# A change to a kernel

A Trainium2 kernel in raw Bass. Each change is traced through the code before it is run; then its result is given, and at the end why.

## The inputs

From the reference program:

~~~python
D_MODEL = 2048
BATCH = 1
SEQ = 256
DEPTH = 1
DEC_BATCH = 8
DEC_SEQ = 1
PAST_LEN = 1024
PAGE_SIZE = 128
EPS = 1e-6
NEG_INF = -1e30
F32 = jnp.float32
POOL_WINDOWS = (2, 4, 8, 16)
POOL_GROUP = D_MODEL // 8
POOL_WIDTH = POOL_GROUP * len(POOL_WINDOWS)
POOL_HIST = max(POOL_WINDOWS) - 1
DIL_CONFIGS = ((128, 1), (512, 4), (2048, 16))
N_DIL = len(DIL_CONFIGS)
DIL_HEAD_DIM = 128
DIL_HEADS = D_MODEL // 256
DIL_WIDTH = DIL_HEADS * DIL_HEAD_DIM
DIL_BLOCK = 128
GLA_HEADS = 4
GLA_KEY_WIDTH = D_MODEL // 2
GLA_VAL_WIDTH = D_MODEL
GLA_DK = GLA_KEY_WIDTH // GLA_HEADS
GLA_DV = GLA_VAL_WIDTH // GLA_HEADS
GLA_RANK = 16
GLA_TAU = 16.0
GLA_CHUNK = 64
N_BRANCH = 3
COL_SIZES = (POOL_WIDTH,) + (DIL_WIDTH,) * (3 * N_DIL) + (GLA_KEY_WIDTH, GLA_KEY_WIDTH, GLA_VAL_WIDTH, GLA_VAL_WIDTH, GLA_RANK, N_BRANCH * D_MODEL)
N_IN = sum(COL_SIZES)
REL_BUCKETS = 32
REL_MAX_DIST = 2048
N_REL_HEADS = N_DIL * DIL_HEADS
MEM_LEN = 256
X_HEADS = 4
D_FF = 11 * D_MODEL // 4
~~~

The reference program's inputs, by name, type and shape:

~~~text
x_prompt: float32 [1, 256, 2048]
x_sample: float32 [8, 1, 2048]
state_pool: float32 [1, 8, 15, 1024]
cache_dil1_kv: float32 [1, 8, 128, 2, 8, 128]
cache_dil2_kv: float32 [1, 8, 512, 2, 8, 128]
cache_dil3_kv: float32 [1, 8, 1024, 2, 8, 128]
state_gla: float32 [1, 8, 4, 256, 512]
cache_mem_kv: float32 [1, 8, 256, 2, 4, 256]
state_ffn_conv: float32 [1, 8, 2, 11264]
mem_prompt: float32 [1, 256, 2048]
rel_bias: float32 [32, 24]
norm_mix_pre: float32 [1, 2048]
norm_mix_post: float32 [1, 2048]
w_in: float32 [1, 2048, 22544]
pool_w: float32 [1, 4, 256, 256]
pool_scale: float32 [1, 1024]
gla_w_a2: float32 [1, 16, 1024]
gla_b_a: float32 [1, 1024]
gla_norm: float32 [1, 2048]
w_br_pool: float32 [1, 1024, 2048]
w_br_dil: float32 [1, 1024, 2048]
w_br_gla: float32 [1, 2048, 2048]
w_mix_out: float32 [1, 2048, 2048]
norm_x_pre: float32 [1, 2048]
norm_x_post: float32 [1, 2048]
norm_mem: float32 [1, 2048]
w_xq: float32 [1, 2048, 1024]
w_xkv: float32 [1, 2048, 2048]
w_xo: float32 [1, 1024, 2048]
norm_ffn_pre: float32 [1, 2048]
norm_ffn_post: float32 [1, 2048]
w_up: float32 [1, 2048, 11264]
conv_w: float32 [1, 3, 11264]
conv_b: float32 [1, 11264]
w_down: float32 [1, 5632, 2048]
~~~

## The kernel

This version passes the check below. Parts that the changes do not touch are left out, as marked.

~~~python
from contextlib import ExitStack
import numpy as np
import concourse.bass as bass
from concourse import mybir
from concourse.alu_op_type import AluOpType as ALU
F32 = mybir.dt.float32
F32R = mybir.dt.float32r
ACT = mybir.ActivationFunctionType
AX = mybir.AxisListType
ds = bass.ds
P = 128
D = 2048
NP = 256
# ... lines 14 to 38 left out
PC_MIXPRE, PC_MIXPOST, PC_XPRE, PC_XPOST, PC_MEM, PC_FPRE, PC_FPOST = range(0, 112, 16)
PC_PSCALE, PC_BA, PC_GNORM, PC_CW, PC_CB = 112, 120, 128, 144, 408
# ... lines 41 to 51 left out
    def at(self, name, body=0):
        return self.sem, body * self.n + (self.n + self.names.index(name) + 1)
# ... lines 54 to 73 left out
    def before(self, b, i=0):
        return self.evac[b], i * self.outs.count(b) + (self.base[b] + 1)
def build(nc, A):
    with ExitStack() as ctx:
# ... lines 78 to 85 left out
        def at(name, shape, off, dt=F32):
            return nc.alloc_sbuf_tensor_at(name, shape, dtype=dt, offset=off, align_bytes=8)
        TB = T * 4
        W_RAW, W_HI, W_LO = (region(RING * SLOT * 4) for _ in range(3))
        R_HH, R_HL = (region(KB * TB) for _ in range(2))
        R_YH, R_YL = (region(FH * TB) for _ in range(2))
# ... lines 92 to 94 left out
        R_Z = region(21984)
# ... lines 96 to 122 left out
        g_qt = at("gla_q", [P, 2, NP], R_Z)
        g_kt = at("gla_k", [P, 2, NP], R_Z + 2048)
        g_kh = at("gla_k_to_end", [P, 2, NP], R_Z + 4096)
        g_vtok = at("gla_v_tokens", [P, 2, 512], R_Z + 6144)
        g_S = at("gla_state", [P, 2, 512], R_Z + 10240)
        g_at = at("gla_scores", [P, 2, P], R_Z + 14336)
        g_o = at("gla_o", [P, 4, T], R_Z + 15360)
        g_var = at("gla_var", [P, T], R_Z + 19584)
# ... lines 131 to 136 stand in the diff
        g_sq = at("gla_o_squared", [P, 4, T], R_Z + 6144)
        g_khtok = at("gla_k_tokens", [P, 2, NP], yt1 + 4224)
        g_sr = at("gla_silu_r", [P, 4, T], yt2)
        g_vs = at("gla_v_sample_tokens", [NS, 512], yt2 + 4224)
        g_Ss = [at(f"gla_state_sample{r}", [P, 2, 512], (R_X + 8448 if r < 2 else R_M) + 4096 * (r % 2))
# ... lines 142 to 211 left out
        bank = [ctx.enter_context(nc.psum_tensor(f"bank{b}", [P, 512], F32)) for b in range(8)]
# ... lines 213 to 234 left out
        PH_PU = Phase(book, 8, [0, 1, 2, 0, 1, 2, 0, 1], 1)
# ... lines 236 to 254 left out
        def steps(name, names):
            counted.append(Steps(sem(name), names))
            return counted[-1]
        A_SET = steps("scalar_setup", "sq0 sq2 root sx0 sx2 " + " ".join(f"hi{t}" for t in range(KB)))
        V_SET = steps("vector_setup", "sq1 var rstd sx1 par " + " ".join(f"lo{t}" for t in range(KB)) + " tz0 tz1 tz2 sb")
        P_SET = steps("tensor_setup", "par " + " ".join(f"x{t}" for t in range(KB)) + " tz0 tz1 tz2 sb")
        G_SET = steps("gpsimd_setup", "ident0 ident ones neg stat keep1 keep apart")
        A_PRE = steps("scalar_gate", "abs exp ln ea")
        V_PRE = steps("vector_gate", " ".join(f"z{t}" for t in range(8)) + " min scale "
# ... lines 264 to 273 stand in the diff
        V_GT = steps("vector_gla_tail", "qm " + " ".join(f"sn{b}_{t}" for b in range(NS) for t in range(2))
                     + " var rstd on osr yl0 yl1 yl2 yl3")
        P_GT = steps("tensor_gla_tail", " ".join(f"os{b}" for b in range(NS)) + " ot ssq")
        A_DIL = steps("scalar_dil", "kv0 kv1 e1 e0")
        V_DIL = steps("vector_dil", "b1_0 b0_0 qk0 b1_1 b0_1 m0 sc0 b1_2 b0_2 qk1 mx1 mx0 rc n1 n0")
        P_DIL = steps("tensor_dil", "s_0 kv0 qs0 s_1 s_2 kv1 qs1")
# ... lines 280 to 286 left out
        A_PO = steps("scalar_pool", "h0 d0 h1 d1 h2 d2 h3 d3 " + " ".join(f"y{t}" for t in range(8)))
        V_PO = steps("vector_pool", "pos cinv " + " ".join(
            (f"l{g - 1} ua{g - 1} ub{g - 1} " if g else "") + " ".join(f"w{g}_{k}" for k in range(g + 1))
            + f" f{g} dp{g} ds{g}" for g in range(4)) + " l3 ua3 ub3")
        P_PO = steps("tensor_pool", "h0 h1 o0 h2 o1 h3 o2 " + " ".join(f"w{t}" for t in range(7)) + " o3")
# ... lines 292 to 298 left out
        A_MM = steps("scalar_memory", "s0 s1 root x0 x1 " + " ".join(f"hi{t}" for t in range(KB)))
        V_MM = steps("vector_memory", "var rstd " + " ".join(f"lo{t}" for t in range(KB)))
        P_MM = steps("tensor_memory", " ".join(f"x{t}" for t in range(KB)))
        mem_in = sem("memory_loaded")
        x2_in = sem("x_loaded_again")
        V_OUT = {"mix": steps("vector_mix_out", "acc0 acc1 acc2"), "mix_end": steps("vector_mix_out_end", "acc0"),
                 "xo": steps("vector_xo", " ".join(f"acc{k}" for k in range(6))),
# ... lines 306 to 309 left out
        for n in range(3):
            tiles = range(KB)
            A_N.append(steps(f"scalar_norm{n}", "root" + (" " + " ".join(f"q{t}" for t in tiles) +
                " root2 " + " ".join(f"hi{t}" for t in tiles) if n < 2 else "")))
            lo = [" ".join(f"lo{4 * c + t}" for t in range(4)) for c in range(4)]
            V_N.append(steps(f"vector_norm{n}", "var rstd " + " ".join(
                f"yr{c} " + " ".join(f"x{4 * c + t}" for t in range(4)) for c in range(4)) + (
                f" var2 rstd2 t0 t1 {lo[0]} t2 {lo[1]} t3 {lo[2]} {lo[3]} zero" if n == 1 else
                " var2 rstd2 " + " ".join(f"t{c} {lo[c]}" for c in range(4)) + " zero" if n == 0 else "")))
            P_N.append(steps(f"tensor_norm{n}", "sum " + (" ".join(f"xt{t}" for t in tiles) + " " if n == 0 else "")
                             + (" ".join(f"s{t}" for t in tiles) if n < 2 else "")))
# ... lines 321 to 328 left out
        def x_names(pieces):
            return " ".join(f"{n}_{h}" for slot in X_ORDER for p, h in slot for n in pieces[p].split())
        P_X = steps("tensor_x", x_names(["sc qs", "pt sp0 sp1", "o sp2 sp3", "sct", "ps", "pv"]))
# ... lines 332 to 369 left out
        S_stored = sem("gla_state_stored")
# ... lines 371 to 375 left out
        def split_hi(act, p, j, i=0, ahead=RING):
# ... lines 377 to 379 left out
            nc.scalar.activation(w_hi[:, r, :], raw[:, r, :], ACT.Copy).then_inc(hi_ready, 1)
# ... lines 381 to 392 left out
        def product(pe, p, j, k, i, blocks, last=True, first=True, fresh=True, cols=T, each=None):
# ... lines 394 to 417 left out
        def wait_loop(pool, *waits):
            for s, value in waits:
                pool.wait_ge(s, value)
            pool.sem_inc(gpsimd_turns, 1)
# ... lines 422 to 432 left out
        def _(sp):
# ... lines 434 to 570 left out
        def _(pool):
# ... lines 572 to 586 left out
            pool.wait_ge(*V_SET.at("tz2"))
            pool.dma_start(d_toep[:, :, 0:383].rearrange("g h d -> h g d"), toep[:, :, 0:383]).then_inc(bias_stored, 16)
            pool.wait_ge(*V_SET.at("sb"))
            pool.dma_start(d_sbias[:, 0:SSEEN + 3], sbias_all[:, 0:SSEEN + 3]).then_inc(bias_stored, 16)
            pool.wait_ge(bias_stored, 32)
# ... lines 592 to 598 stand in the diff
                    for r in range(2):
# ... lines 600 to 606 stand in the diff
                return A[name][0, b][ds(h, 1)].rearrange("a (t p) v -> p (a t) v", p=P)
            def ss_load(h, q):
                r = q % 2
                if q < 2:
                    wait_loop(pool, P_GT.at(f"os{2 * q + 5}", h - 1), (vs_stored, h * 16 + 16))
# ... lines 612 to 618 left out
            def gla_tail(h):
                for q in range(2):
                    ss_load(h, q)
                for q in range(4):
                    wait_loop(pool, V_GT.at(f"sn{2 * q + 1}_1", h))
# ... lines 624 to 634 left out
            pool.wait_ge(S_stored, 4 * 16)
# ... lines 636 to 689 left out
            for h in range(1, 4):
                for half in range(2):
                    pool.wait_ge(*V_X.at(f"k{4 * half + 3}_{h - 1}"))
# ... lines 693 to 704 left out
        def _(act):
# ... lines 706 to 731 left out
            for m, x, n in ours:
                nc.scalar.activation(x, x, ACT.Copy, scale=stat[0:n, 9 + m:10 + m]).then_inc(A_SET(f"sx{m}"), 1)
            def first_hi(c):
                act.wait_ge(slot_loaded[c], 16)
                nc.scalar.activation(w_hi[:, c, :], raw[:, c, :], ACT.Copy).then_inc(hi_ready, 1)
            first_hi(0)
            act.wait_ge(*V_SET.at("par"))
            for t in range(KB):
                act.wait_ge(*P_SET.at(f"x{t}"))
                nc.scalar.activation(h_hi[:, t, :], bank[3 + t % 4][:, 0:T], ACT.Copy,
                                     scale=param(PC_MIXPRE, t)).then_inc(A_SET(f"hi{t}"), 1)
# ... lines 743 to 746 left out
            nc.scalar.activation(ga[:, :], bank[0][0:16, 0:T], ACT.Copy).then_inc(evac[0], 1)
# ... lines 748 to 751 left out
            nc.scalar.activation(gtmp[:, :, :], gtmp[:, :, :], ACT.Exp, scale=-1.0).then_inc(A_PRE("exp"), 1)
            act.wait_ge(*A_PRE.at("exp"))
            nc.scalar.activation(gtmp[:, :, :], gtmp[:, :, :], ACT.Ln, bias=1.0).then_inc(A_PRE("ln"), 1)
            act.wait_ge(*V_PRE.at("scan7"))
            nc.scalar.activation(la[:, :, NP:T], la[:, :, NP:T], ACT.Exp).then_inc(A_PRE("ea"), 1)
            act.wait_ge(*A_PRE.at("ea"))
            act.wait_ge(*G_PRE.at("at0"))
            act.wait_ge(bias_stored, 32)
            for g in range(3):
                diagonals = bass.AP(tensor=d_toep.tensor, offset=g * 8 * 384 + P - 1, ap=[[384, 8], [-1, P], [1, NP]])
# ... lines 762 to 778 stand in the diff
                    if 4 <= j < 8:
                        nc.scalar.activation(g_vT[:, j - 4, :], bank[p.outs[j]][:, 0:T], ACT.Copy)\
                            .then_inc(evac[p.outs[j]], 1)
                    if j >= 8:
                        if j == 8:
                            act.wait_ge(*V_GT.at("osr", h - 1))
                        nc.scalar.activation(g_sr[:, j - 8, :], bank[p.outs[j]][:, 0:T], ACT.Silu)\
                            .then_inc(evac[p.outs[j]], 1)
                    split_hi(act, p, j, h)
                    tail(j)
# ... lines 789 to 798 stand in the diff
                        if not isinstance(h, int):
# ... lines 800 to 810 stand in the diff
                if k < 5:
                    for b in TAIL_SEQS[k]:
                        act.wait_ge(ss_in[b // 2 % 2], h * 64 + (b // 4 * 32 + 32))
                        for t in range(2):
                            st = g_Ss[b % 4][:, t, :]
                            nc.scalar.activation(st, st, ACT.Copy, scale=la[:, ds(h * 2 + t, 1), NP + b])\
                                .then_inc(A_GT(f"sd{b}_{t}"), 1)
                if k == 5:
                    act.wait_ge(*P_GT.at("os7", h))
                    nc.scalar.activation(g_om[:, :], bank[5][0:NS, :], ACT.Copy).then_inc(A_GT("om"), 1)
                if k == 6:
                    act.wait_ge(*P_GT.at("ot", h))
                    nc.scalar.activation(g_o[:, :, NP:T], bank[5][:, 0:32].rearrange("p (v b) -> p v b", b=NS),
                                         ACT.Copy).then_inc(A_GT("os"), 1)
                    act.wait_ge(*A_GT.at("os", h))
                    act.wait_ge(S_stored, h * 16 + 16)
                    nc.scalar.activation(g_sq[:, :, :], g_o[:, :, :], ACT.Square).then_inc(A_GT("sq"), 1)
                if k == 7:
                    act.wait_ge(*V_GT.at("var", h))
                    nc.scalar.activation(g_var[:, :], g_var[:, :], ACT.Sqrt).then_inc(A_GT("root"), 1)
                if k == 8:
                    act.wait_ge(*V_GT.at("osr", h))
                    for v in range(4):
                        nc.scalar.activation(y_hi[:, ds(h * 4 + v, 1), :], g_o[:, v:v + 1, :], ACT.Copy,
                                             scale=param(PC_GNORM, h * 4 + v)).then_inc(A_GT(f"yh{v}"), 1)
            gla_head(0, lambda k: None)
            with act.Fori(1, 4) as h:
                gla_head(h, lambda k: gla_tail(k, h - 1))
            for j in range(3):
# ... lines 840 to 847 stand in the diff
            for k in range(3, 9):
                gla_tail(k, 3)
            with act.Fori(0, 4) as i:
                p = PH_GLA_B
# ... lines 852 to 865 left out
            def copy(out, in_):
                return nc.scalar.activation(out, in_, ACT.Copy)
            def dil_body(h, tail, first=False):
                p = PH_DIL
                for j in range(9):
# ... lines 871 to 885 left out
                    if j == 8:
                        for n, (sc, st, mx) in enumerate(((s1, 0, "mx1"), (s0, 1, "mx0"))):
                            act.wait_ge(*V_DIL.at(mx, h))
                            flat = sc[:, :, :].rearrange("p g k -> p (g k)")
                            nc.scalar.activation(flat, flat, ACT.Exp, bias=dst[:, st:st + 1],
# ... lines 891 to 946 left out
            for j in range(8):
# ... lines 948 to 954 left out
                ps, u = bank[PH_PU.outs[j]], u_ctx[:, j % 4, :]
                copy(u[:, UP:UP + NP], ps[:, 0:NP])
                copy(u[:, US + 15:US + 16 * NS:16], ps[:, NP:T]).then_inc(evac[PH_PU.outs[j]], 1)
# ... lines 958 to 965 left out
            def pool_scaled(k):
                if k != 4:
                    return
                for t in range(8):
# ... lines 970 to 973 left out
                    nc.scalar.activation(y_hi[:, t, :], bank[PH_PW.outs[t]][:, 0:T], ACT.Copy,
                                         scale=param(PC_PSCALE, t)).then_inc(A_PO(f"y{t}"), 1)
# ... lines 976 to 1061 left out
            def x_piece(p, h):
                if p == 0:
# ... lines 1064 to 1068 left out
                    for m in range(2):
                        nc.scalar.activation(xp[:, m, :], bank[3][:, m * NP:(m + 1) * NP], ACT.Exp, scale=1.0 / 16,
                                             bias=xst[:, 2 + m:3 + m], accum_out=xst[:, 4 + m:5 + m])\
                            .then_inc(A_X(f"e{m}_{h}"), 1)
# ... lines 1073 to 1122 left out
            for half, (up, up_e, down, down_e) in enumerate(PH_FFN):
                def conv(p, S, V, j, i, n):
                    kind, q = j % 2, j // 2
                    col = half * FH + kind * FT
                    if kind:
                        act.wait_ge(*p.saved(j - 1, i))
                        g = cg[:, q, :]
                        nc.scalar.activation(g, g, ACT.Gelu_apprx_tanh).then_inc(S(f"g{q}"), 1)
# ... lines 1131 to 1137 left out
                    nc.scalar.activation(c, bank[p.outs[j]][:, 0:T], ACT.Identity, scale=param(PC_CW + 176 + col, n),
                                         bias=param(PC_CB + col, n)).then_inc(S(f"c{j}"), 1)
                    copy(unew[:, ds(n + col, 1), :], bank[p.outs[j]][:, None, NP - 2:T]).then_inc(S(f"n{j}"), 1)
                    if kind:
                        act.wait_ge(*V.at(f"m{q}", i))
                        copy(y_hi[:, ds(n, 1), :], cv[:, q:q + 1, :]).then_inc(S(f"hi{q}"), 1)
# ... lines 1144 to 1149 left out
                def down_tile(p, S, k, i, n):
                    for r in range(2):
# ... lines 1152 to 1156 left out
                        if r and half == 1:
                            act.wait_ge(*p.saved(k, i))
                            act.wait_ge(*(V_OUT["down"].at(f"acc{k}", i - 1) if S == "down" else V_OUT["down"].at("acc0", 4)))
                            nc.scalar.activation(sqr[:, k:k + 1, :], merged[:, ds(n, 1), :], ACT.Square)\
                                .then_inc(A_OUT[S](f"sq{k}"), 1)
# ... lines 1162 to 1173 left out
        def _(pe):
# ... lines 1175 to 1198 left out
            at0 = 0
            for g in range(3):
                nc.tensor.matmul(bank[6][0:8, at0:at0 + DSLOTS[g]], relx[:, 8 * g:8 * g + 8],
                                 onehot[:, off + at0:off + at0 + DSLOTS[g]], start=True, stop=True)
                at0 += DSLOTS[g]
            for g in range(3):
                mm = nc.tensor.matmul(bank[6][0:8, SSEEN + g:SSEEN + g + 1], relx[:, 8 * g:8 * g + 8],
                                      onehot[:, off + SSEEN + g:off + SSEEN + g + 1], start=True, stop=True)
            mm.then_inc(P_SET("sb"), 1)
            def gla_head(h, tail):
                p = PH_GLA
                for j in range(12):
# ... lines 1211 to 1217 stand in the diff
                        mm.then_inc(P_GLA("t_kh"), 1)
                    if j == 5:
                        pe.wait_ge(*p.saved(3, h))
# ... lines 1221 to 1232 stand in the diff
                            mm.then_inc(P_GLA(f"t_v{m}"), 1)
                        pe.wait_ge(*V_GT.at("var", h - 1))
                        for v in range(4):
                            mm = turn(bank[5][0:NS, v * P:v * P + P], g_vT[:, v, NP:T], P)
                        mm.then_inc(P_GLA("t_vs"), 1)
                    def intra(m, name):
                        for v in range(4):
# ... lines 1240 to 1258 stand in the diff
                        pe.wait_ge(*G_GLA.at("mask", h))
                        intra(0, "o0a")
                        update(0, "u0")
                    if j == 10:
# ... lines 1263 to 1275 stand in the diff
                        pe.wait_ge(*V_GT.at(f"sn{b}_1", h))
                        if b == 0:
                            pe.wait_ge(*A_GLA.at("o1", h))
                        for t in range(2):
# ... lines 1280 to 1311 left out
            def y_ready(n):
                return V_GT.at("yl3", 2) if n < 12 else V_GT.at(f"yl{n - 12}", 3)
# ... lines 1314 to 1354 left out
            def dil_tail(k, h):
# ... lines 1356 to 1363 left out
                if k == 2:
# ... lines 1365 to 1368 left out
                    for g in range(3):
                        nc.tensor.matmul(bank[7][:, 0:NP], kvtok[:, g, 1, 0, :], pT[:, g, 0:NP], start=g == 0, stop=False,
                                         skip_group_check=True)
# ... lines 1372 to 1387 left out
                if k == 7:
# ... lines 1389 to 1391 left out
                    for g in range(3):
                        nc.tensor.matmul(bank[7][:, 32:40], vnew[:, g, :], pdiag[:, g, :], start=g == 0, stop=False,
                                         skip_group_check=True)
# ... lines 1395 to 1517 left out
            def spread(h, n):
# ... lines 1519 to 1521 left out
                mm.then_inc(P_X(f"sp{n}_{h}"), 1)
            def x_piece(p, h):
# ... lines 1524 to 1549 left out
                if p == 2:
# ... lines 1551 to 1557 left out
                    for n in (2, 3):
                        pe.wait_ge(*V_X.at(f"k{2 * (n - 2) + 1}_{h}"))
# ... lines 1560 to 1606 left out
            for half, (up, up_e, down, down_e) in enumerate(PH_FFN):
# ... lines 1608 to 1613 left out
                def down_slot(p, k, r, i):
                    product(pe, p, 2 * k + r, k, i, over(y_hi, y_lo, FH // 2, 0, r * FH // 2), first=r == 0,
                            last=r == 1).then_inc(projected, 1)
# ... lines 1617 to 1649 left out
        def _(dve):
            dve.wait_ge(x_loaded, 48)
            dve.wait_ge(*G_SET.at("stat"))
            nc.vector.tensor_tensor_reduce(out=junk[1][:, :], in0=xtok[:, 1, :], in1=xtok[:, 1, :], scale=1.0, scalar=0.0,
                                           op0=ALU.mult, op1=ALU.add, accum_out=stat[:, 1:2]).then_inc(V_SET("sq1"), 1)
            dve.wait_ge(*V_SET.at("sq1"))
            dve.wait_ge(*A_SET.at("sq2"))
            nc.vector.tensor_scalar(stat[:, 3:6], stat[:, 0:3], 1.0 / D, EPS, ALU.mult, ALU.add).then_inc(V_SET("var"), 1)
# ... lines 1658 to 1681 left out
            for t in range(8):
                dve.wait_ge(*P_PRE.at(f"z{t}"))
                nc.vector.tensor_scalar(la[:, t, :], bank[3 + t % 4][:, 0:T], param(PC_BA, t), None, ALU.add)\
# ... lines 1685 to 1689 left out
            nc.vector.tensor_scalar(la[:, :, :], la[:, :, :], 1.0 / 16, None, ALU.mult).then_inc(V_PRE("scale"), 1)
            dve.wait_ge(*V_PRE.at("scale"))
            dve.wait_ge(*G_SET.at("keep"))
            for t in range(8):
                nc.vector.tensor_tensor_scan(la[:, t, 0:NP], scan_keep[:, :], la[:, t, 0:NP], 0.0,
                                             ALU.mult, ALU.add).then_inc(V_PRE(f"scan{t}"), 1)
            def gla_head(h, tail):
                p = PH_GLA
                for j in range(12):
                    ps = bank[p.outs[j]]
                    dve.wait_ge(projected, p.c(j, h) + 1)
                    if j == 0:
                        dve.wait_ge(*A_GLA.at("dec", h))
                    if j < 2:
                        nc.vector.tensor_scalar(g_qs[:, ds(h * 2 + j, 1), :], ps[:, None, NP:T], 1.0 / 16, None,
                                                ALU.mult).then_inc(V_GLA(f"qs{j}"), 1)
                        nc.vector.scalar_tensor_tensor(out=g_qt[:, j, :], in0=ps[:, 0:NP], scalar=1.0 / 16,
                                                       in1=g_qt[:, j, :], op0=ALU.mult, op1=ALU.mult)\
# ... lines 1708 to 1718 stand in the diff
                            dve.wait_ge(*P_GLA.at(f"t_v{m}", h))
                            nc.vector.tensor_copy(g_vtok[:, m, :], bank[6 + m][:, :]).then_inc(V_GLA(f"vtok{m}"), 1)
                    tail(j)
                    if j == 4:
# ... lines 1723 to 1743 stand in the diff
                    dve.wait_ge(*V_GLA.at("qs1", h))
                    nc.vector.tensor_copy(g_qm[:, :, :, :].rearrange("p t b c -> p t (b c)")[:, :, 0:NS * NS:NS + 1],
                                          g_qs[:, ds(h * 2, 2), :]).then_inc(V_GT("qm"), 1)
                if k < 5:
                    for b in TAIL_SEQS[k]:
                        dve.wait_ge(vb_in[b // 2 % 2], h * 32 + (b // 4 * 16 + 16))
                        dve.wait_ge(*A_GT.at(f"sd{b}_1", h))
                        for t in range(2):
                            st = g_Ss[b % 4][:, t, :]
                            nc.vector.scalar_tensor_tensor(out=st, in0=g_vb[:, b % 4, :],
                                                           scalar=g_ks[:, ds(h * 2 + t, 1), b], in1=st,
                                                           op0=ALU.mult, op1=ALU.add).then_inc(V_GT(f"sn{b}_{t}"), 1)
                if k == 7:
                    dve.wait_ge(*P_GT.at("ssq", h))
                    nc.vector.tensor_scalar(g_var[:, :], bank[5][:, 32:32 + T], 1.0 / 512, EPS, ALU.mult, ALU.add)\
                        .then_inc(V_GT("var"), 1)
                    dve.wait_ge(*A_GT.at("root", h))
                    nc.vector.reciprocal(g_rstd[:, :], g_var[:, :]).then_inc(V_GT("rstd"), 1)
                    dve.wait_ge(*V_GT.at("rstd", h))
                    nc.vector.tensor_tensor(g_o[:, :, :], g_o[:, :, :], g_rstd[:, None, :].to_broadcast([P, 4, T]),
                                            ALU.mult).then_inc(V_GT("on"), 1)
                    dve.wait_ge(*V_GT.at("on", h))
                    nc.vector.tensor_tensor(g_o[:, :, :], g_o[:, :, :], g_sr[:, :, :], ALU.mult).then_inc(V_GT("osr"), 1)
                if k == 8:
                    dve.wait_ge(*V_GT.at("osr", h))
                    for v in range(4):
                        dve.wait_ge(*A_GT.at(f"yh{v}", h))
                        row = ds(h * 4 + v, 1)
                        nc.vector.scalar_tensor_tensor(out=y_lo[:, row, :], in0=g_o[:, v:v + 1, :],
                                                       scalar=param(PC_GNORM, h * 4 + v),
                                                       in1=y_hi[:, row, :].bitcast(F32),
                                                       op0=ALU.mult, op1=ALU.subtract).then_inc(V_GT(f"yl{v}"), 1)
# ... lines 1776 to 1809 left out
            def dil_bias(h, g):
# ... lines 1811 to 1814 left out
                nc.vector.scalar_tensor_tensor(out=s1[:, g, :], in0=late, scalar=SC, in1=btab[:, g, :],
                                               op0=ALU.mult, op1=ALU.add).then_inc(V_DIL(f"b1_{g}"), 1)
# ... lines 1817 to 1823 left out
            def dil_cached(h, g, st):
# ... lines 1825 to 1830 left out
                nc.vector.tensor_reduce(sct[0:n, g, :], kcache[0:n, :, :], AX.X, ALU.add).then_inc(st(f"sc{g}"), 1)
# ... lines 1832 to 1857 left out
            def dil_tail(k, h):
# ... lines 1859 to 1864 left out
                if k == 2:
# ... lines 1866 to 1870 left out
                    for g in range(3):
                        if g:
                            dve.wait_ge(*V_DT.at(f"nw{g - 1}", h))
                        nc.vector.tensor_tensor_reduce(out=qk_junk[:, :], in0=qkvs[:, g, 0:E], in1=qkvs[:, g, E:2 * E],
                                                       scale=1.0, scalar=0.0, op0=ALU.mult, op1=ALU.add,
# ... lines 1876 to 1911 left out
            def pair_sums(p_g, p_b, p_e, ring, tmp, tail, B, E_, early=None):
# ... lines 1913 to 1920 left out
                def pair(p, j, k, i, g0, n, S, s0, gate_wait):
                    dve.wait_ge(projected, p.c(j, i) + 1)
                    for r in range(2):
                        dve.wait_ge(*gate_wait(g0 + r))
                        if S is E_ and s0 == 0:
                            dve.wait_ge(*B.at(f"add{r + 2}", 2))
                        else:
                            dve.wait_ge(*S.at(f"add{(s0 + r + 2) % 4}", i if s0 else i - 1))
# ... lines 1929 to 1932 left out
                        nc.vector.tensor_tensor(m, m, tmp[:, r:r + 1, :], ALU.add).then_inc(S(f"add{s0 + r}"), 1)
# ... lines 1934 to 1961 left out
            for j in range(8):
# ... lines 1963 to 1972 left out
                for k in range(g + 1):
                    if k:
                        dve.wait_ge(*V_PO.at(f"w{g}_{k - 1}"))
                    first, by = (2 << k) - 1, 1 << k
                    nc.vector.tensor_tensor(wsum[k % 2][:, :, first:UW], src[:, :, first:UW],
                                            src[:, :, first - by:UW - by], ALU.add).then_inc(V_PO(f"w{g}_{k}"), 1)
                    src = wsum[k % 2]
                dve.wait_ge(*V_PO.at(f"w{g}_{g}"))
# ... lines 1981 to 2012 left out
            def add_squares(p, S, j, k, i, before):
                dve.wait_ge(*p.saved(k, i))
                dve.wait_ge(*before)
                nc.vector.tensor_tensor(acc[:, :], acc[:, :], sqr[:, k % 3, :], ALU.add).then_inc(V_OUT[S](f"acc{k}"), 1)
# ... lines 2017 to 2041 left out
            def norm(n, g_post, g_pre):
# ... lines 2043 to 2052 left out
                for c in range(4):
# ... lines 2054 to 2056 left out
                    for t in range(4 * c, 4 * c + 4):
# ... lines 2058 to 2060 left out
                        nc.vector.scalar_tensor_tensor(out=xres[:, t, :], in0=merged[:, t, :], scalar=param(g_post, t),
                                                       in1=old, op0=ALU.mult, op1=ALU.add).then_inc(V(f"x{t}"), 1)
# ... lines 2063 to 2115 left out
            def cached(h, b, mt):
                dve.wait_ge(kc_in[b // 4], (h + 1) * NS // 2 * 16)
                return nc.vector.tensor_tensor_reduce(
                    out=kc2[:, b, mt, :], in0=kc2[:, b, mt, :], in1=bank[5 + (b // 2) % 2][:, (b % 2) * NP:(b % 2 + 1) * NP],
                    scale=1.0, scalar=0.0, op0=ALU.mult, op1=ALU.add, accum_out=xsct[:, mt, b:b + 1])
            def x_piece(p, h):
                if p == 0:
# ... lines 2123 to 2130 left out
                    for m in range(2):
                        nc.vector.tensor_scalar(xp[:, m, :], xp[:, m, :], xst[:, 6 + m:7 + m], None, ALU.mult)\
                            .then_inc(V_X(f"n{m}_{h}"), 1)
                if p in (1, 2):
# ... lines 2135 to 2140 left out
                    for n in (2 * p - 2, 2 * p - 1):
                        dve.wait_ge(*P_X.at(f"sp{n}_{h}"))
                        for k in range(2):
# ... lines 2144 to 2148 left out
                            ins.then_inc(V_X(f"k{b}_{h}"), 1)
# ... lines 2150 to 2190 left out
            for half, (up, up_e, down, down_e) in enumerate(PH_FFN):
                def conv(p, S, V, j, i, n):
# ... lines 2193 to 2195 left out
                    dve.wait_ge(*S.at(f"n{j}", i))
# ... lines 2197 to 2205 left out
                    if kind:
                        dve.wait_ge(*S.at(f"g{q}", i))
# ... lines 2208 to 2210 left out
                        dve.wait_ge(*S.at(f"hi{q}", i))
# ... lines 2212 to 2219 left out
                def down_tile(p, S, k, i, n):
                    for r in range(2):
# ... lines 2222 to 2225 left out
                        if r and half == 1:
# ... lines 2227 to 2229 left out
                            dve.wait_ge(*A_OUT[S].at(f"sq{k}", i))
                            if S == "down":
                                dve.wait_ge(*V_OUT[S].at(f"acc{(k + 2) % 3}", i if k else i - 1))
                            else:
                                dve.wait_ge(*V_OUT["down"].at("acc2", 4))
                            nc.vector.tensor_tensor(acc[:, :], acc[:, :], sqr[:, k, :], ALU.add)\
                                .then_inc(V_OUT[S](f"acc{k}"), 1)
# ... lines 2237 to 2291 left out
~~~

## The check

Each version is built for the chip and then run in the instruction-level simulator with its race detector on. The run must end, and the outputs must be finite and agree with the reference within bounds. A version can fail by a data race, a semaphore race, a deadlock, NaN or inf, wrong values, a read of memory that it has not written, or a refusal by the build. The simulator fills memory that was never written with NaN and refuses most reads of bytes that still belong to an earlier tile.

## Change 1, to the kernel above

~~~diff
--- before.py
+++ after.py
@@ -131,6 +131,7 @@
         g_rstd = at("gla_rstd", [P, T], R_Z + 20640)
         g_ks = at("gla_k_sample", [P, 8, NS], R_Z + 21696)
         g_dec = at("gla_chunk_decay", [P, 2, 4], R_Z + 21952)
+        g_kx = at("gla_k_even_to_end", [P, 2, 2, 64], R_Z + 19584)
         g_qs = at("gla_q_sample", [P, 8, NS], R_X + 16640)
         yt1, yt2 = R_YH + KB * TB, R_YL + KB * TB
         g_vT = at("gla_v", [P, 4, T], yt1)
@@ -264,10 +265,11 @@
                       + " ".join(f"scan{t}" for t in range(8)))
         P_PRE = steps("tensor_gate", " ".join(f"z{t}" for t in range(8)))
         G_PRE = steps("gpsimd_gate", "at0")
-        A_GLA = steps("scalar_gla", "exp_q exp_k " + " ".join(f"exp_h{n}" for n in range(8))
-                      + " dec at0 at1 at2 at3 vs o0 o1")
-        V_GLA = steps("vector_gla", "qs0 qs1 kh0 ks0 kh1 ks1 khtok vtok0 vtok1 S0_0 S0_1 S1_0 S1_1 S2_0 S2_1 S3_0 S3_1")
-        P_GLA = steps("tensor_gla", "t_kh a t_v0 t_v1 t_vs o0a u0 o1a i1 u1 i2 u2 i3 u3")
+        A_GLA = steps("scalar_gla", "exp_q exp_k " + " ".join(f"exp_x{n} exp_s{n}" for n in range(4))
+                      + " dec at0 at1 vs o0 o1")
+        V_GLA = steps("vector_gla", "qs0 qs1 " + " ".join(f"kx{t} ko{t} ke{t}_0 ke{t}_1 ks{t}" for t in range(2))
+                      + " khtok qx0 qx1 d23 vtok0 vtok1 S0_0 S0_1 S1_0 S1_1")
+        P_GLA = steps("tensor_gla", "t_kh a t_v0 t_v1 t_vs o0a u0 o1a i1 u1")
         G_GLA = steps("gpsimd_gla", "mask")
         A_GT = steps("scalar_gla_tail", " ".join(f"sd{b}_{t}" for b in range(NS) for t in range(2))
                      + " om os sq root yh0 yh1 yh2 yh3")
@@ -592,7 +594,7 @@
             pool.wait_ge(*V_PRE.at("scan7"))
             nc.gpsimd.memset(g_at[:, :, :], 0.0).then_inc(G_PRE("at0"), 1)
             def gla_head(h):
-                wait_loop(pool, A_GLA.at("at3", h))
+                wait_loop(pool, A_GLA.at("at1", h))
                 nc.gpsimd.affine_select(out=g_at[:, :, :], in_=g_at[:, :, :], compare_op=ALU.is_ge, fill=0.0, base=0,
                                         pattern=[[0, 2], [1, P]], channel_multiplier=-1).then_inc(G_GLA("mask"), 1)
                 if not isinstance(h, int):
@@ -600,7 +602,7 @@
                         wait_loop(pool, (ss_out[r], h * 64))
                 wait_loop(pool, A_GLA.at("vs", h))
                 pool.dma_start(d_vs[ds(h, 1)].rearrange("a b v -> (a b) v"), g_vs[:, :]).then_inc(vs_stored, 16)
-                wait_loop(pool, V_GLA.at("S3_1", h))
+                wait_loop(pool, V_GLA.at("S1_1", h))
                 pool.dma_start(A["gla_p"][0, 0][ds(h, 1)].rearrange("a (t p) v -> p (a t) v", p=P),
                                g_S[:, :, :]).then_inc(S_stored, 16)
             def states(name, h, b):
@@ -762,17 +764,18 @@
                 act.dma_start(d_btab[g], diagonals).then_inc(bt_made, 16)
             def gla_head(h, tail):
                 p = PH_GLA
-                act.wait_ge(*P_GLA.at("i3", h - 1))
-                act.wait_ge(*V_GLA.at("S3_1", h - 1))
+                act.wait_ge(*P_GLA.at("i1", h - 1))
+                act.wait_ge(*V_GLA.at("S1_1", h - 1))
                 pair = la[:, ds(h * 2, 2), :]
                 nc.scalar.activation(g_qt[:, :, :], pair[:, :, 0:NP], ACT.Exp).then_inc(A_GLA("exp_q"), 1)
                 nc.scalar.activation(g_kt[:, :, :], pair[:, :, 0:NP], ACT.Exp, scale=-1.0).then_inc(A_GLA("exp_k"), 1)
-                for n in range(8):
-                    t, k = n // 4, n % 4
+                for n in range(4):
+                    t, m = n // 2, n % 2
                     tile = la[:, ds(h * 2 + t, 1), :]
-                    nc.scalar.activation(g_kh[:, t, 64 * k:64 * k + 64], tile[:, 0, 64 * k:64 * k + 64], ACT.Exp,
-                                         scale=-1.0, bias=tile[:, 0, 64 * k + 63:64 * k + 64])\
-                        .then_inc(A_GLA(f"exp_h{n}"), 1)
+                    for name, out, c in ((f"exp_x{n}", g_kx[:, t, m, :], P * m),
+                                         (f"exp_s{n}", g_kh[:, t, P * m + 64:P * m + P], P * m + 64)):
+                        nc.scalar.activation(out, tile[:, 0, c:c + 64], ACT.Exp, scale=-1.0,
+                                             bias=tile[:, 0, c + 63:c + 64]).then_inc(A_GLA(name), 1)
                 nc.scalar.activation(g_dec[:, :, :], pair[:, :, 63:NP:64], ACT.Exp).then_inc(A_GLA("dec"), 1)
                 for j in range(12):
                     act.wait_ge(projected, p.c(j, h) + 1)
@@ -789,10 +792,10 @@
                     if j == 5:
                         act.wait_ge(*P_GLA.at("a", h))
                         act.wait_ge(*P_GLA.at("o1a", h - 1))
-                        for n in range(4):
-                            m, q = n // 2, 64 * (n % 2)
-                            nc.scalar.activation(g_at[q:q + 64, m, q:q + 64],
-                                                 bank[4][q:q + 64, m * P + q:m * P + q + 64], ACT.Copy)\
+                        scores = bank[4][:, 0:NP].rearrange("p (m c) -> p m c", c=P)
+                        for n in range(2):
+                            q = 64 * n
+                            nc.scalar.activation(g_at[q:q + 64, :, q:P], scores[q:q + 64, :, q:P], ACT.Copy)\
                                 .then_inc(A_GLA(f"at{n}"), 1)
                     if j == 8:
                         act.wait_ge(*P_GLA.at("t_vs", h))
@@ -800,11 +803,11 @@
                             act.wait_ge(vs_stored, h * 16)
                         nc.scalar.activation(g_vs[:, :], bank[5][0:NS, :], ACT.Copy).then_inc(A_GLA("vs"), 1)
                     if j == 10:
-                        act.wait_ge(*P_GLA.at("i1", h))
+                        act.wait_ge(*P_GLA.at("o0a", h))
                         nc.scalar.activation(g_o[:, :, 0:P], bank[4][:, :].rearrange("p (v c) -> p v c", c=P),
                                              ACT.Copy).then_inc(A_GLA("o0"), 1)
                     if j == 11:
-                        act.wait_ge(*P_GLA.at("i3", h))
+                        act.wait_ge(*P_GLA.at("i1", h))
                         nc.scalar.activation(g_o[:, :, P:NP], bank[5][:, :].rearrange("p (v c) -> p v c", c=P),
                                              ACT.Copy).then_inc(A_GLA("o1"), 1)
             def gla_tail(k, h):
@@ -840,8 +843,8 @@
                 p = PH_GLA_G
                 act.wait_ge(projected, p.c(j) + 1)
                 if j == 0:
-                    act.wait_ge(*P_GLA.at("u3", 3))
-                    act.wait_ge(*V_GLA.at("S3_1", 3))
+                    act.wait_ge(*P_GLA.at("u1", 3))
+                    act.wait_ge(*V_GLA.at("S1_1", 3))
                 nc.scalar.activation(gates[:, j, :], bank[p.outs[j]][:, 0:T], ACT.Sigmoid).then_inc(evac[p.outs[j]], 1)
                 split_hi(act, p, j)
                 gla_tail(j, 3)
@@ -1211,7 +1214,7 @@
                     product(pe, p, j, j, h, H_BLOCKS).then_inc(projected, 1)
                     tail(j)
                     if j == 4:
-                        pe.wait_ge(*V_GLA.at("kh1", h))
+                        pe.wait_ge(*V_GLA.at("ke1_1", h))
                         for m in range(2):
                             for t in range(2):
                                 mm = turn(bank[3][:, m * NP + t * P:m * NP + t * P + P], g_kh[:, t, m * P:m * P + P], P)
@@ -1221,12 +1224,17 @@
                         pe.wait_ge(*A_GLA.at("o0", h - 1))
                         for m in range(2):
                             for t in range(2):
-                                mm = nc.tensor.matmul(bank[4][:, m * P:m * P + P], g_kt[:, t, m * P:m * P + P],
-                                                      g_qt[:, t, m * P:m * P + P], start=t == 0, stop=t == 1)
+                                nc.tensor.matmul(bank[4][:, m * P:m * P + P], g_kt[:, t, m * P:m * P + P],
+                                                 g_qt[:, t, m * P:m * P + P], start=t == 0, stop=t == 1)
+                        for m in range(2):
+                            for t in range(2):
+                                c = m * P + 64
+                                mm = nc.tensor.matmul(bank[4][0:64, c:c + 64], g_kx[:, t, m, :],
+                                                      g_qt[:, t, c:c + 64], start=t == 0, stop=t == 1)
                         mm.then_inc(P_GLA("a"), 1)
                     if j == 8:
                         pe.wait_ge(*p.saved(7, h))
-                        pe.wait_ge(*V_GLA.at("S3_1", h - 1))
+                        pe.wait_ge(*V_GLA.at("S1_1", h - 1))
                         for m in range(2):
                             for v in range(4):
                                 mm = turn(bank[6 + m][:, v * P:v * P + P], g_vT[:, v, m * P:m * P + P], P)
@@ -1240,19 +1248,17 @@
                             mm = nc.tensor.matmul(bank[4 + m][:, v * P:v * P + P], g_vtok[:, m, v * P:v * P + P],
                                                   g_at[:, m, :], start=v == 0, stop=False, skip_group_check=True)
                         mm.then_inc(P_GLA(name), 1)
-                    def inter(n, name):
+                    def inter(name):
                         for v in range(4):
                             for t in range(2):
-                                c = v * P + 64 * (n % 2)
-                                mm = nc.tensor.matmul(bank[4 + n // 2][:, c:c + 64], g_S[:, t, v * P:v * P + P],
-                                                      g_qt[:, t, 64 * n:64 * n + 64], start=False,
-                                                      stop=v == 3 and t == 1, skip_group_check=True)
+                                mm = nc.tensor.matmul(bank[5][:, v * P:v * P + P], g_S[:, t, v * P:v * P + P],
+                                                      g_qt[:, t, P:NP], start=False, stop=v == 3 and t == 1,
+                                                      skip_group_check=True)
                         mm.then_inc(P_GLA(name), 1)
-                    def update(n, name):
-                        q, m = 64 * (n % 2), n // 2
+                    def update(m, name):
                         for t in range(2):
-                            mm = nc.tensor.matmul(bank[6 + t][:, :], g_khtok[q:q + 64, m, t * P:t * P + P],
-                                                  g_vtok[q:q + 64, m, :], start=True, stop=True)
+                            mm = nc.tensor.matmul(bank[6 + t][:, :], g_khtok[:, m, t * P:t * P + P], g_vtok[:, m, :],
+                                                  start=True, stop=True)
                         mm.then_inc(P_GLA(name), 1)
                     if j == 9:
                         pe.wait_ge(*V_GLA.at("vtok1", h))
@@ -1263,13 +1269,8 @@
                         pe.wait_ge(*A_GLA.at("vs", h))
                         intra(1, "o1a")
                         pe.wait_ge(*V_GLA.at("S0_1", h))
-                        inter(1, "i1")
+                        inter("i1")
                         update(1, "u1")
-                    if j == 11:
-                        for n in (2, 3):
-                            pe.wait_ge(*V_GLA.at(f"S{n - 1}_1", h))
-                            inter(n, f"i{n}")
-                            update(n, f"u{n}")
             def gla_tail(k, h):
                 if 1 <= k < 6:
                     for b in TAIL_SEQS[k - 1]:
@@ -1708,11 +1709,28 @@
                             .then_inc(evac[p.outs[j]], 1)
                     elif j < 4:
                         t = j - 2
-                        nc.vector.tensor_tensor(g_kh[:, t, :], ps[:, 0:NP], g_kh[:, t, :], ALU.mult)\
-                            .then_inc(V_GLA(f"kh{t}"), 1)
+                        k_in_chunks = ps[:, 0:NP].rearrange("p (m n c) -> p m n c", n=2, c=64)
+                        kh_in_chunks = g_kh[:, t, :].rearrange("p (m n c) -> p m n c", n=2, c=64)
+                        nc.vector.tensor_tensor(g_kx[:, t, :, :], k_in_chunks[:, :, 0, :], g_kx[:, t, :, :], ALU.mult)\
+                            .then_inc(V_GLA(f"kx{t}"), 1)
+                        nc.vector.tensor_tensor(kh_in_chunks[:, :, 1, :], k_in_chunks[:, :, 1, :],
+                                                kh_in_chunks[:, :, 1, :], ALU.mult).then_inc(V_GLA(f"ko{t}"), 1)
+                        dve.wait_ge(*V_GLA.at(f"kx{t}", h))
+                        for m in range(2):
+                            nc.vector.tensor_scalar(kh_in_chunks[:, m, 0, :], g_kx[:, t, m, :],
+                                                    g_dec[:, t, 2 * m + 1:2 * m + 2], None, ALU.mult)\
+                                .then_inc(V_GLA(f"ke{t}_{m}"), 1)
                         nc.vector.tensor_copy(g_ks[:, ds(h * 2 + t, 1), :], ps[:, None, NP:T]).then_inc(V_GLA(f"ks{t}"), 1)
                         nc.vector.tensor_tensor(g_kt[:, t, :], ps[:, 0:NP], g_kt[:, t, :], ALU.mult)\
                             .then_inc(evac[p.outs[j]], 1)
+                    if j == 6:
+                        dve.wait_ge(*P_GLA.at("a", h))
+                        for t in range(2):
+                            last = g_qt[:, t, NP - 64:NP]
+                            nc.vector.tensor_scalar(last, last, g_dec[:, t, 2:3], None, ALU.mult)\
+                                .then_inc(V_GLA(f"qx{t}"), 1)
+                        nc.vector.tensor_tensor(g_dec[:, :, 3:4], g_dec[:, :, 2:3], g_dec[:, :, 3:4], ALU.mult)\
+                            .then_inc(V_GLA("d23"), 1)
                     split_lo(dve, p, j, h)
                     if j == 8:
                         for m in range(2):
@@ -1723,21 +1741,19 @@
                         dve.wait_ge(*P_GLA.at("t_kh", h))
                         nc.vector.tensor_copy(g_khtok[:, :, :].rearrange("p a b -> p (a b)"), bank[3][:, :])\
                             .then_inc(V_GLA("khtok"), 1)
-                    if j >= 9:
-                        for n in ([0], [1], [2, 3])[j - 9]:
-                            dve.wait_ge(*P_GLA.at(f"u{n}", h))
-                            if n == 0:
-                                if not isinstance(h, int):
-                                    dve.wait_ge(S_stored, h * 16)
-                            else:
-                                dve.wait_ge(*V_GLA.at(f"S{n - 1}_1", h))
-                            for t in range(2):
-                                if n == 0:
-                                    nc.vector.tensor_copy(g_S[:, t, :], bank[6 + t][:, :]).then_inc(V_GLA(f"S0_{t}"), 1)
-                                else:
-                                    nc.vector.scalar_tensor_tensor(
-                                        out=g_S[:, t, :], in0=g_S[:, t, :], scalar=g_dec[:, t, n:n + 1],
-                                        in1=bank[6 + t][:, :], op0=ALU.mult, op1=ALU.add).then_inc(V_GLA(f"S{n}_{t}"), 1)
+                    if j == 9:
+                        dve.wait_ge(*P_GLA.at("u0", h))
+                        if not isinstance(h, int):
+                            dve.wait_ge(S_stored, h * 16)
+                        for t in range(2):
+                            nc.vector.tensor_copy(g_S[:, t, :], bank[6 + t][:, :]).then_inc(V_GLA(f"S0_{t}"), 1)
+                    if j == 10:
+                        dve.wait_ge(*P_GLA.at("u1", h))
+                        dve.wait_ge(*V_GLA.at("S0_1", h))
+                        for t in range(2):
+                            nc.vector.scalar_tensor_tensor(
+                                out=g_S[:, t, :], in0=g_S[:, t, :], scalar=g_dec[:, t, 3:4], in1=bank[6 + t][:, :],
+                                op0=ALU.mult, op1=ALU.add).then_inc(V_GLA(f"S1_{t}"), 1)
             def gla_tail(k, h):
                 if k == 0:
                     dve.wait_ge(*P_GT.at("os7", h - 1))
~~~

### Trace

1. Hunks in order.
- SBUF: `g_kx` [P, 2, 2, 64] fp32 at R_Z + 19584.
- Names: A_GLA, V_GLA and P_GLA get new step lists.
- Pool: waits `at1` before the mask and `S1_1` before storing `g_S`.
- ACT head: waits `i1`, `S1_1`; `exp_x` fills `g_kx`, `exp_s` fills odd 64-blocks of `g_kh`.
- ACT j == 5: two copies from bank 4 to `g_at`. ACT j == 10 and 11: `o0` waits `o0a`, `o1` waits `i1`.
- ACT gates: wait `u1`, `S1_1`.
- PE: `t_kh` waits `ke1_1`; extra score matmuls into bank[4][0:64]; `inter` on bank 5 only; `update` with K = 128; j == 11 block gone.
- DVE: `kx`, `ko`, `ke` at j = 2, 3; `qx`, `d23` at j = 6; states only at j = 9 and 10.

2. Space. `g_kx` is 2·2·64·4 = 1024 bytes, 19584 to 20608. `g_var` at 19584 has T = 256 + 8 = 264 columns, 1056 bytes, to 20640. The new buffer lies wholly inside `g_var`; `g_o` ends at 15360 + 4224 = 19584, so it is untouched. No growth.

3. Can `g_kx` of head h meet `g_var` of head h-1? `g_var` is written in `gla_tail(7, h-1)`, run inside head h at j = 7. The readers of `g_kx` are DVE `kx`/`ke` (j = 2, 3) and PE in the `a` matmuls (j = 5). DVE executes `dve.wait_ge(*P_GLA.at("a", h))` at j = 6, before `tail(7)`, and PE waited `ke1_1` before `a`. So all reads are finished. In the other direction, `exp_x` of head h+1 must follow the uses of `g_var` in `tail(7, h-1)`. ACT waits `V_GLA.at("S1_1", h)`, issued by DVE at j = 10 after DVE itself waited `rstd` and `on`; ACT also waited `osr` at k = 8. Closed. Tail 7 of head 3 follows the last `exp_x`.

4. At head 0 these bytes are first written earlier than before. What else occupied R_Z is declared in left-out lines. ACT has passed `ea`, `at0` (which follows `scan7`) and `bias_stored` 32, and the neighbours `g_qt`, `g_kt`, `g_kh` and `g_dec` in the same region are overwritten at that same point. The printed lines show no later user.

5. Step order against names. ACT: exp_q, exp_k, x0, s0, x1, s1, x2, s2, x3, s3, dec, at0, at1, vs (j = 8), o0 (10), o1 (11): 16 names, matching. DVE: qs0, qs1, then kx, ko, ke_0, ke_1, ks for t = 0 and t = 1, khtok (j = 4), qx0, qx1, d23 (j = 6), vtok0, vtok1 (8), S0 (9), S1 (10): 22 names, matching. PE: t_kh, a, t_v0, t_v1, t_vs, o0a, u0, o1a, i1, u1: 10, matching. For h = 0, `S1_1` at -1 gives -22 + 22 = 0 and `i1` gives -10 + 9 = -1, the same -1 that `i3` gave as -14 + 13. Both are already met.

6. `g_kx` and `g_kh` contents. n = 0..3 gives (t, m) = (0,0), (0,1), (1,0), (1,1); c = 128m for x and 128m + 64 for s, bias the last column of each chunk. All 256 elements per partition of `g_kx` are written. DVE waited `dec` at j = 0, which counts every exp. `kx` multiplies chunk 2m of k; `ko` chunk 2m+1; `ke` waits `kx{t}` and writes chunk 2m of `g_kh` as `g_kx` times `g_dec[2m+1]`, for m = 1 index 3. Thus every column of `g_kh` is written before `ke1_1` (count 11 in the body), on which `t_kh` waits. The bank is released by the later `evac` on `g_kt`. The operands are one PSUM and one SBUF input, which the Trainium skill's PSUM page permits.

7. Scores. The first pass gives bank 4 columns 0..255 on 128 partitions. Pass two, m = 0, writes [0:64, 64:128], m = 1 [0:64, 192:256]. Does the second `start=True` spoil sums? The skill's PSUM page says `first_mm` clears bits over bank × written quadrants, not data. All first-pass sums are complete; t = 0 overwrites its 64 columns, t = 1 adds on set bits, and m = 0 is complete before m = 1 clears. The value is q·exp(la_i) times k decayed to the even chunk's end, which is the right cross term.

8. `g_at`: copy 0 takes rows 0:64, columns 0:128; copy 1 rows 64:128, columns 64:128. The lower-left block stays zero from the memset, and `affine_select` keeps i ≥ j. Copies wait `o1a` of h-1; Pool waits `at1`. Complete.

9. Rescaling. At j = 6, `g_qt[192:256]` is multiplied by `g_dec[2]`. Its earlier reader is `a`, waited. Its next reader, `i1`, follows `S0_1`, counted after `qx1`. `d23` overwrites index 3; its readers `ke0_1` and `ke1_1` precede `a` through PE. `S1` waits `S0_1`, so `d23` is visible. Does that `a` wait make a cycle? DVE has already waited `projected` for j = 6, which PE issues after `a`. No cycle.

10. State. `u0` contracts 128 rows, chunk 0 decayed by D1 and chunk 1 to its end. S1 = S0·D2·D3 + u1. `inter` adds S0 for chunk 2 and D2·S0 for chunk 3. Pair 0 needs no prior state. These agree with the chunked recurrence.

11. Banks 6 and 7: `u0` follows `vtok1`; `u1` follows `S0_1`, the copy out of both; the next `t_v` follows `S1_1`. Bank 5: `o1` waits `i1`; `vs` was waited before `intra(1)`; the tail waits `o1`. Bank 4: after `o0a` nothing writes it until the next `a`, which waits `o0` of h-1. So `o0` reading while PE works on bank 5 meets no collision.

12. Bank 4's group now has `stop=False` throughout, since no `inter` touches it. Does `o0` read an open group? `intra` passes `skip_group_check=True`, and the PSUM page says `last_mm` has no observable effect and a synchronised read mid-group is allowed. `intra(0)` writes all 512 columns: v = 0 clears the bits, the others overwrite. The next `a` starts with `start=True` and no skip flag; whether the check holds the skipped group as pending is not printed. A remaining doubt, not a fault.

13. Removed waits. `g_sq` overlays `g_vtok` and 128 bytes of `g_S`. ACT's head start waits `S1_1` of h-1, which follows `u1` and therefore both readers, and k = 6 still waits `S_stored`. Gates wait `u1`, the last PE name. Pool's store waits `S1_1`, and `S0` still waits `S_stored` for h ≥ 1. ACT's `o1` at j = 11 depends on DVE at the latest through `S0_1` at j = 9, so the order has no loop.

14. The riskiest new access is `g_kx` on top of `g_var`; the `a` wait at j = 6 and `S1_1` at the head start close it. The algebra agrees and the counts match. Only the unstopped bank 4 group and left-out lines leave doubt. The forecast is a pass.

Verdict before the run: it passes the check (chance of passing: 82 in 100).

### Result

The version failed with a data race.

~~~text
RaceCondition: Single-core race (core 0)
WRITE(gla_o_82) without proper synchronization with prior op READ(gla_o_82) which is DVE instruction #139, but this WRITE is only synchronized with DVE instructions through #138.
Prior Instruction I-14616 : DVE TensorScalarPtr out=[dt.float32r@y_lo_55_set:R[DVE_tmp_14614][[5808, 128], [1, 264]]] in=[dt.float32@gla_o_82_set:[[1056, 128], [1, 264]], dt.float32@parameters_60_set:R[DVE_tmp_14621][[512, 128], [1, 1]], dt.float32@y_hi_54_set:R[DVE_tmp_14623][[5808, 128], [1, 264]]] op0=AluOpType.mult reverse0=False op1=AluOpType.subtract reverse1=False apply_transpose=False is_tensor_scalar_addr=False is_scalar_tensor_tensor=True is_tensor_tensor_scan=False negate_second_output=False  update:S[vector_gla_tail]++1
Current Instruction I-2447 : ACT Activation wait:S[tensor_gla]>=R[Activation_tmp_2444] out=[dt.float32@gla_o_82_set:[[1056, 128], [264, 4], [1, 128]]] in=[dt.float32@bank4_set:[[512, 128], [1, 512]], 0, 1, 0] func=ActivationFunctionType.Copy  update:S[scalar_gla]++1
~~~

## Trying a fix

The current instruction is `o0`, ACT's copy of bank 4 into `g_o[:, :, 0:P]`. The prior one is a DVE `yl` instruction of `gla_tail(8, h - 1)`, reading `g_o` over all 264 columns. DVE runs it inside head h at j == 8, after `vtok1`. PE waits only `vtok1` and the mask before `o0a`, so the changed wait `P_GLA.at("o0a", h)` need not follow any `yl`; hence the cover to #138 and not #139. The old `i1` wait followed `S0_1`, which DVE issues at j == 9, after `yl3`. A repair must order `o0` behind `yl3` of head h-1. A direct wait suffices and keeps `o0a` as the data wait. `o1` needs none: its `i1` still follows `S0_1`.

~~~diff
--- before.py
+++ after.py
@@ -805,4 +805,5 @@
                     if j == 10:
                         act.wait_ge(*P_GLA.at("o0a", h))
+                        act.wait_ge(*V_GT.at("yl3", h - 1))
                         nc.scalar.activation(g_o[:, :, 0:P], bank[4][:, :].rearrange("p (v c) -> p v c", c=P),
                                              ACT.Copy).then_inc(A_GLA("o0"), 1)
~~~

`yl3` is the last V_GT step, so its count covers all four reads of `g_o`, and DVE waited each `yh` before them. ACT issues `yh3` at j == 8, ahead of this wait, so no cycle forms; at head 0 the count is zero. The next V_GT increment, `qm`, follows `dec` of the next head and so this wait. The remaining risk is a second fault in later heads or in left-out lines; a pass is likely. Chance of passing: 88 in 100.

The patched version passed the check.

The pass confirms that `o0` needed `yl3`; the patched version was not run on a chip. It cures the race. Three corrections: PE waits more than `vtok1` and the mask before `o0a`, such as `V_GT.at("var", h - 1)`, all too early; and head 3 has no next `dec`, yet `qm` is safe, ordered after the counted `yl3`. At head 0 the count is not zero: the printed `at` adds `self.n`, so `yl3` at body -1 gives 25, the number of V_GT names. That this wait is already met there rests on left-out lines, and the passing run bears it out.

## Why change 1 failed

The Trainium skill's architecture page gives the rule: engines run in parallel, and unsynchronised access to one memory is a hazard. Before the change, `o0` waited `i1`, which PE issued after `S0_1`, and so the order came through PE. VectorE's queue is strict FIFO, so `yl3` covers all four reads. On a chip a late DVE could put head `h` values into head `h - 1`'s `y_lo`; not run.

The trace in hindsight. Step 11 is true of the banks but stopped short. It took `o0` only as a reader of bank 4: "So `o0` reading while PE works on bank 5 meets no collision." Its output, `g_o[:, :, 0:P]`, was never checked against the previous head's readers.

Step 13, "Removed waits", went over `g_sq`, the gates and Pool's store, but skipped the printed replacement of `P_GLA.at("i1", h)` by `P_GLA.at("o0a", h)`. Listing what `i1` implied would have shown the gap: `pe.wait_ge(*V_GLA.at("S0_1", h))` stands before `inter("i1")`, and DVE runs `tail(j)` at j = 8 ahead of the j = 9 copy.

Step 14 is false where it says that "Only the unstopped bank 4 group and left-out lines leave doubt": the fault lay in printed lines, and the riskiest access was `o0` writing `g_o`, not `g_kx` on `g_var`. The totals of names in step 5 and the 11 in step 6 are right. Step 5's values for head 0, 0 and -1, are false: they leave out the `self.n` that the printed `at` adds, which gives 22 for `S1_1`, 9 for `i1` and 13 for the old `i3`. That those waits are met at head 0 rests on left-out lines and on the passing run. Step 12's doubt did not matter: the patched version keeps the unstopped group and passes.

To carry over. When a wait is moved to an earlier step of another engine, list every engine's progress that the old step implied through its own waits. Check the waiting instruction's output buffer, as well as its input, against earlier uses of those bytes, such as reads from the previous loop trip.
